# A change to a kernel

A Trainium2 kernel in raw Bass. Each change is traced through the code before it is run; then its result is given, and at the end why.

## The inputs

From the reference program:

~~~python
D_MODEL = 1024
BATCH = 1
SEQ = 256
DEPTH = 2
N_MIXERS = 2
SB_HEADS = 16
SB_HEAD_DIM = D_MODEL // SB_HEADS
Q_BLOCK = 128
RET_HEADS = 8
RET_QK_DIM = D_MODEL // RET_HEADS
RET_V_DIM = 2 * RET_QK_DIM
RET_CHUNK = 128
ROPE_BASE = 10000.0
N_EXPERTS = 16
N_GROUPS = 4
EXPERTS_PER_GROUP = N_EXPERTS // N_GROUPS
TOP_K = 2
D_EXPERT = D_MODEL // 2
N_SB = (DEPTH + 1) // 2
N_RET = DEPTH // 2
DEEPNORM_ALPHA = (2 * DEPTH) ** 0.25
DEEPNORM_BETA = (8 * DEPTH) ** -0.25
LN_EPS = 1e-5
DEPTH_2 = 1
SSM_WIDTH = D_MODEL // 2
SSM_GROUP = 16
SSM_GROUPS = SSM_WIDTH // SSM_GROUP
SSM_STATE = 64
DT_MIN = 1e-3
DT_MAX = 1e-1
ATTN_HEADS = 8
ATTN_KV_HEADS = 2
HEAD_DIM = 64
ATTN_WIDTH = ATTN_HEADS * HEAD_DIM
IDX_HEADS = 8
IDX_DIM = 32
TOPK_MAX = 256
ROPE_THETA = 10000.0
NEG_BIG = -1e30
PEER_HEADS = 8
PEER_KEYS = 128
PEER_EXPERTS = PEER_KEYS * PEER_KEYS
PEER_KEY_DIM = 128
PEER_TOPK = 16
PEER_CHUNK = 128
NORM_EPS = 1e-6
IN_WIDTH = sum(IN_SPLITS)
_drawn_inputs = setup_inputs
def setup_inputs(seed=0):
    out = dict(first_inputs(seed))
    for name, value in second_inputs(seed + 1).items():
        if name != "x":
            out[name + "_2"] = value
    return out
def setup_inputs(seed=0):
    import zlib
    import numpy as np
    out = dict(_drawn_inputs(seed))
    spreads = {}
    factors = {'ret_gn_g': 2.8,
     'a_re_2': 200.0,
     'norm_f_g_2': 22.945,
     'a_im_2': 30.376,
     'log_dt_2': 30.824,
     'b_re_2': 37.92,
     'b_im_2': 37.152,
     'c_re_2': 35.232,
     'c_im_2': 38.168}
    for name, (base, spread) in spreads.items():
        noise = np.random.default_rng([zlib.crc32(name.encode()), seed]).standard_normal(out[name].shape)
        drawn = base * np.exp(spread * noise) if base else spread * noise
        out[name] = __import__('jax').numpy.asarray(drawn.astype(out[name].dtype))
    for name, factor in factors.items():
        out[name] = (out[name] * factor).astype(out[name].dtype)
    return out
~~~

## The kernel

This version passes the check below. Parts that the changes do not touch are left out, as marked.

~~~python
from contextlib import ExitStack
import concourse.bass as bass
import numpy as np
from concourse import mybir
from concourse.alu_op_type import AluOpType as ALU
F32 = mybir.dt.float32
BF16 = mybir.dt.bfloat16
I32 = mybir.dt.int32
F32R = mybir.dt.float32r
U32 = mybir.dt.uint32
ACT = mybir.ActivationFunctionType
AX = mybir.AxisListType
P = 128
T = 256
TT = T // P
D = 1024
# ... lines 17 to 20 left out
DEPTH = 2
ALPHA = float((2 * DEPTH) ** 0.25)
# ... lines 23 to 26 left out
RET_HEADS = 8
RET_V = 2 * D // RET_HEADS
EXPERTS = 16
GROUPS = 4
PER_GROUP = EXPERTS // GROUPS
# ... lines 32 to 44 left out
MODS = 3 * KD
SPLIT_K = 2 * KD
# ... lines 47 to 53 left out
class Core:
    def __init__(self, nc, ctx, inputs):
        self.nc = nc
        self.ctx = ctx
        self.A = inputs
        self.fetched = 0
        self.bank = ctx.enter_context(nc.psum_tensor("bank", [P, 8, 512], F32))
        self.consts = self.sb("consts", [P, 7, P])
        self.ident = self.consts[:, 0, :]
        self.tri_neg = self.consts[:, 1, :]
        self.ones_neg = self.consts[:, 2, :]
        self.swap128 = self.consts[:, 3, :]
        self.swap64 = self.consts[:, 4, :]
        self.swap32 = self.consts[:, 5, :]
        self.iota = self.consts[:, 6, :]
        self.x = self.sb("x", [P, TT, D])
        self.landed = [nc.alloc_semaphore(f"landed{s}") for s in range(RING)]
        self.chunk_used = nc.alloc_semaphore("chunk_used")
        self.stored = nc.alloc_semaphore("stored")
        self.stage_sems = []
        self.loaded = nc.alloc_semaphore("consts_loaded")
        self.small_loaded = nc.alloc_semaphore("small_loaded")
    def sb(self, name, shape, dt=F32):
        return self.ctx.enter_context(self.nc.sbuf_tensor(name, shape, dt))
    def sem(self, name):
        self.stage_sems.append(self.nc.alloc_semaphore(name))
        return self.stage_sems[-1]
# ... lines 81 to 85 left out
    def __init__(self, eng, sem):
        self.eng, self.sem, self.n = eng, sem, 0
# ... lines 88 to 93 left out
    def do(self, ins):
        self.step(ins)
        self.settle()
# ... lines 97 to 103 left out
    K.fetched = max(K.fetched, upto)
def wait_chunk(pe, K, n):
    pe.wait_ge(K.landed[n % RING], 16 * (n // RING + 1))
def feature_product(pe, K, n, xT, bank0, slot=None, land=None):
# ... lines 108 to 116 left out
def token_product(pe, K, n, xT, banks, cols=COLS, kt=KD, start=True, stop=True):
    wait_chunk(pe, K, n)
    w = K.ring[:, n % RING, 0:kt * cols].rearrange("p (k c) -> p k c", k=kt)
    for tt in range(TT):
# ... lines 121 to 124 left out
class SplitProducts:
    Q = 4
    def __init__(self, K, scope, name, n0, x=None, x_done=False):
        split = lambda n, shape: scope.enter_context(K.nc.sbuf_tensor(f"{name}_{n}", [P] + shape, F32R))
        self.K, self.n0 = K, n0
        self.w_hi, self.w_lo = split("w_hi", [self.Q, KD * P]), split("w_lo", [self.Q, KD * P])
        self.x_done = x_done
        self.x_hi, self.x_lo = x or (split("x_hi", [KD, T]), split("x_lo", [KD, T]))
        self.hi_made, self.lo_made, self.used, self.x_high, self.x_low = (
            K.sem(f"{name}_{s}") for s in ("w_high", "w_low", "w_used", "x_high", "x_low"))
# ... lines 135 to 146 left out
    def high_quarter(self, act, n, q, by_columns):
        if q == 0:
            act.wait_ge(self.K.landed[n % RING], 16 * (n // RING + 1))
        done = self.Q * (n - self.n0) + q
# ... lines 151 to 154 left out
    def high(self, act, n, by_columns):
        for q in range(self.Q):
            self.high_quarter(act, n, q, by_columns)
    def low(self, pool, n, by_columns):
        for q in range(self.Q):
            pool.wait_ge(self.hi_made, self.Q * (n - self.n0) + q + 1)
            pool.tensor_tensor(self.shaped(self.w_lo, q, by_columns), self.quarter(n, q, by_columns),
                               self.shaped(self.w_hi, q, by_columns).bitcast(F32), ALU.subtract).then_inc(self.lo_made, 1)
    def feature_product(self, pe, n, bank0):
        if not self.x_done:
            pe.wait_ge(self.x_low, 1)
        for q in range(self.Q):
            pe.wait_ge(self.lo_made, self.Q * (n - self.n0) + q + 1)
            out = self.K.bank[:, bank0 + q // 2, (q % 2) * T:(q % 2 + 1) * T]
            high, low = (self.shaped(w, q, True) for w in (self.w_hi, self.w_lo))
# ... lines 170 to 176 left out
    def token_quarter(self, pe, n, q, banks, x=None, part=0, start=True, stop=True):
        x_hi, x_lo = x or (self.x_hi, self.x_lo)
        pe.wait_ge(self.lo_made, self.Q * (n - self.n0) + q + 1)
        high, low = (self.shaped(w, q, False) for w in (self.w_hi, self.w_lo))
        for tt in range(TT):
            for k2 in range(2):
                k, mine = 2 * q + k2, slice(tt * P, (tt + 1) * P)
# ... lines 184 to 187 left out
    def feature_step(self, pe, n, k, banks):
        if k == 0:
            pe.wait_ge(self.lo_made, self.Q * (n - self.n0 + 1))
        for q in range(self.Q):
            out = self.K.bank[:, banks[q], 0:T]
            high, low = (self.shaped(w, q, True)[:, k, :] for w in (self.w_hi, self.w_lo))
# ... lines 194 to 207 left out
    K.hT = sb("hT", [P, KD, T])
    K.mod = sb("mod", [P, 3 * D])
    K.ring = sb("ring", [P, RING, CHUNK])
    K.c_row = sb("c_row", [P, D])
    K.mods, K.mod_bias = sb("mods", [P, 4, MODS]), sb("mod_bias", [P, 4, MODS])
    K.ln_cols, K.cols = sb("ln_cols", [P, 2, 4, KD]), sb("cols", [P, 2, KD])
    K.router, K.router_b = sb("router", [P, KD, EXPERTS]), sb("router_b", [P, EXPERTS])
def split_buffers(K, scope):
    K.halves = scope.enter_context(K.nc.sbuf_tensor("halves", [P, 2, KD * T], F32R))
    K.x_hi, K.x_lo = (K.halves[:, i, :].rearrange("p (k t) -> p k t", k=KD) for i in range(2))
class Modulations:
    def __init__(self, K, scope, name, blocks, slots):
        self.K, self.blocks, self.slots = K, blocks, slots
        self.ring = scope.enter_context(K.nc.sbuf_tensor(f"{name}_mod_ring", [P, slots, D], F32))
        self.junk = K.mod[:, D:2 * D].bitcast(BF16).rearrange("p (b k) -> p b k", b=2)
        self.landed = [K.sem(f"{name}_mod_in{i}") for i in range(slots)]
        self.used = K.sem(f"{name}_mod_used")
# ... lines 225 to 239 left out
def norm_columns(dve, c, K, norm, row):
    c.do(dve.tensor_tensor(K.mods[:, row, 0:SPLIT_K], K.mods[:, row, 0:SPLIT_K], K.mod_bias[:, row, 0:SPLIT_K], ALU.add))
    shift, scale = (K.mods[:, row, i:SPLIT_K:2] for i in range(2))
# ... lines 243 to 245 left out
class GateRow:
    def __init__(self, K, name, row, banks):
        self.K, self.row, self.banks = K, row, banks
        self.column, self.diagonal, self.made, self.taken = (
            K.sem(f"{name}_gate_{s}") for s in ("column", "diagonal", "made", "taken"))
        self.diag = K.mod[:, 0:D].rearrange("p (k f) -> p k f", k=KD)
    def vector(self, dve):
        gate = self.K.mods[:, self.row, SPLIT_K:MODS]
        dve.tensor_tensor(gate, gate, self.K.mod_bias[:, self.row, SPLIT_K:MODS], ALU.add).then_inc(self.column, 1)
    def scalar_diagonal(self, act, ks=range(KD)):
        act.wait_ge(self.column, 1)
        for k in ks:
            gate = self.K.mods[:, self.row, SPLIT_K + k:SPLIT_K + k + 1]
# ... lines 259 to 264 left out
    def scalar_take(self, act):
        for i in range(2):
            act.wait_ge(self.made, i + 1)
            act.activation(self.K.mod[:, 2 * D + i * 512:2 * D + (i + 1) * 512], self.K.bank[:, self.banks + i, :], ACT.Copy,
                           scale=-1.0).then_inc(self.taken, 1)
# ... lines 270 to 272 left out
def turn_tokens(pe, K, h, h_ready, turned):
    for tt in range(TT):
# ... lines 275 to 278 left out
    last.then_inc(turned, 1)
def evacuate_turned(act, K, turned, evac):
    act.wait_ge(turned, 1)
    for b in range(4):
        act.activation(K.hT[:, 2 * b:2 * b + 2, :], K.bank[:, (6 + b) % 8, :].rearrange("p (k t) -> p k t", k=2),
                       ACT.Copy).then_inc(evac, 1)
def router_logits(pe, K, norm, tt):
    pe.wait_ge(norm.h_first, tt + 1)
    pe.wait_ge(norm.h_second, tt + 1)
    for k in range(KD):
# ... lines 289 to 302 stand in the diff
            pe.wait_ge(self.x_ready, 2 * tt + half + 1)
            for k in range(4 * half, 4 * half + 4):
                last = pe.transpose(self.K.bank[:, 4 + 2 * tt + half, k % 4 * P:(k % 4 + 1) * P],
                                    self.K.x[:, tt, k * P:(k + 1) * P], self.K.ident)
            last.then_inc(self.turned, 1)
    def scalar_std(self, act, tt):
        act.wait_ge(self.var_ready, tt + 1)
        act.activation(self.std[:, tt:tt + 1], self.mv[:, tt, 1:2], ACT.Sqrt, bias=self.eps[:]).then_inc(self.std_ready, 1)
    def scalar_take(self, act, tt):
        K, mine = self.K, slice(tt * P, (tt + 1) * P)
        act.wait_ge(self.turned, 2 * tt + 1)
        for k in range(4):
# ... lines 315 to 336 stand in the diff
        K, c, s = self.K, self.c, self.s
        dve.wait_ge(self.std_ready, tt + 1)
        c.do(dve.reciprocal(self.std[:, tt:tt + 1], self.std[:, tt:tt + 1]))
        for half in range(2):
            cols = slice(half * 512, (half + 1) * 512)
            dve.tensor_scalar(K.x[:, tt, cols], s[:, tt, cols], self.mv[:, tt, 0:1], self.std[:, tt:tt + 1], ALU.subtract,
                              ALU.mult).then_inc(self.x_ready, 1)
    def vector_take(self, dve, tt):
        K, c, mine = self.K, self.c, slice(tt * P, (tt + 1) * P)
        dve.wait_ge(self.turned, 2 * tt + 2)
        for k in range(4, KD):
            last = dve.tensor_scalar(K.hT[:, k, mine], K.bank[:, 5 + 2 * tt, (k - 4) * P:(k - 3) * P], K.cols[:, 0, k:k + 1],
                                     K.cols[:, 1, k:k + 1], ALU.mult, ALU.add)
        last.then_inc(self.h_second, 1)
        if self.split:
            for half in range(2):
                dve.wait_ge(self.x_high, 2 * tt + half + 1)
                ks = slice(4 * half, 4 * half + 4)
                c.step(dve.tensor_tensor(K.x_lo[:, ks, mine], K.hT[:, ks, mine], K.x_hi[:, ks, mine].bitcast(F32), ALU.subtract))
# ... lines 356 to 358 left out
def stick_breaking_stage(K):
# ... lines 360 to 363 left out
    with ExitStack() as stage:
# ... lines 365 to 376 left out
        with ExitStack() as scope, nc.Block() as block:
            products = SplitProducts(K, scope, "sb_in", n0, (K.x_hi, K.x_lo), True)
            c_in, small_in, c_wide, turned, cols_ready, h_raw, h_made, x_high, x_low, bias_ready, chain = (
# ... lines 380 to 458 left out
            def _(act):
# ... lines 460 to 473 left out
                for k in range(KD):
# ... lines 475 to 480 left out
                    act.activation(K.hT[:, k, :], K.hT[:, k, :], ACT.Identity,
                                   bias=K.mods[:, 0, 2 * k:2 * k + 1], scale=K.mods[:, 0, 2 * k + 1:2 * k + 2]).then_inc(h_made, 1)
# ... lines 483 to 587 left out
        with ExitStack() as scope, nc.Block() as block:
            s = scope.enter_context(nc.sbuf_tensor("sb_norm_s", [P, TT, D], F32))
            norm = LayerNorm(K, scope, "sb", s)
            gate = GateRow(K, "sb", 0, 4)
# ... lines 592 to 648 left out
def moe_stage(K, layer):
# ... lines 650 to 652 left out
    s_ = lambda s: K.sem(f"{name}_{s}")
    exp_ready, exp_made, group_ready, ranks_made, weights_ready, flag_ready = (
        s_(s) for s in ("exp_ready", "exp_made", "group", "ranks", "weights", "flag"))
    silu_done, prod_done, hidden_done, chain, spread, copied = (
        s_(s) for s in ("silu", "prod", "hidden", "dve", "spread", "copied"))
    with ExitStack() as stage:
        sb = lambda n, s, dt=F32: stage.enter_context(nc.sbuf_tensor(f"{name}_{n}", s, dt))
        with ExitStack() as dense:
            w_room = dense.enter_context(nc.sbuf_tensor(f"{name}_w_room", [P, EXPERTS * T], F32))
        y_hi = sb("y_hi", [P, GROUPS, D], F32R)
        with ExitStack() as dense:
            room = dense.enter_context(nc.sbuf_tensor(f"{name}_room", [P, EXPERTS * T], F32))
        slots_lo = sb("slots_lo", [P, KD, GROUPS * P], F32R)
        slots_hi = sb("slots_hi", [P, KD, GROUPS * P], F32R)
# ... lines 667 to 673 stand in the diff
        hot = sb("hot", [P, TT, GROUPS, P], F32R)
        hotT = sb("hotT", [P, GROUPS, T], F32R)
        eq = sb("eq", [P, TT, P])
        gated_s, hidden_s = sb("gated_s", [P, COLS]), sb("hidden_s", [P, COLS])
        slot_w = sb("slot_w", [P, EXPERTS])
        if norm.last:
            x_added, squared, hn_ready, hn_turned, hn_taken, gain_in = (
                s_(s) for s in ("x_added", "squared", "hn", "hn_turned", "hn_taken", "gain_in"))
            hn = room[:, 0:2 * D].rearrange("p (t d) -> p t d", t=TT)
            ss, rms_eps = sb("ss", [P, TT]), sb("rms_eps", [P, 1])
        Q = 4
        split = lambda n, shape: stage.enter_context(nc.sbuf_tensor(f"{name}_{n}", [P] + shape, F32R))
# ... lines 686 to 743 left out
        def weigh(dve, c):
# ... lines 745 to 755 left out
            dve.tensor_tensor(col[:, 4, :], top[:, :, 1], top[:, :, 0], ALU.subtract).then_inc(exp_ready, 1)
            c.settle()
            c.do(dve.tensor_copy(top_f[:], top_i[:]))
        def combine(dve, c):
# ... lines 760 to 763 left out
            for tt in range(TT):
                for m in range(2):
                    c.step(dve.tensor_scalar(pick[:, m, :], K.iota[:, 0:EXPERTS], top_f[:, tt, m:m + 1],
                                             col[:, 6 + m, tt:tt + 1], ALU.is_equal, ALU.mult))
# ... lines 768 to 775 stand in the diff
        def number(i, r):
            return r if i is None else PER_GROUP * i + (PER_GROUP + r)
        def chunk(i, r, m):
            if i is None:
                return max(3 * r - 1, 0) + m, 0
            return 3 * (PER_GROUP + r) - 1 + m, 3 * PER_GROUP * i
        def tensor_gathered(pe):
            pe.sem_inc(q_used, Q)
# ... lines 784 to 796 left out
            def spread_hot():
# ... lines 798 to 804 left out
                for g in range(GROUPS):
                    mine = slice(g * PER_GROUP, (g + 1) * PER_GROUP)
# ... lines 807 to 817 left out
            def up_product(i, r, m):
                def product(q, high, low):
                    for k in (2 * q, 2 * q + 1):
                        if i is None:
                            x_high, x_low = slots_hi[:, k, 0:P], slots_lo[:, k, 0:P]
                            if r == 0 and m == 0:
                                pe.wait_ge(slots_l, k + 1)
                        else:
                            x_high, x_low = (s[:, k, (i + 1) * P:(i + 2) * P] for s in (slots_hi, slots_lo))
# ... lines 827 to 837 left out
            def down_product(c, e, r):
                def product(q, high, low):
                    x_high, x_low = hid_hi[:, q * P:(q + 1) * P], hid_lo[:, q * P:(q + 1) * P]
# ... lines 841 to 876 left out
            pe.wait_ge(gate.taken, 2)
            def scatter(tt, dh, groups):
                for g in groups:
                    for n, half in enumerate((y_hi, y_lo)):
                        last = pe.matmul(K.bank[:, 2 * tt + dh, :], hotT[:, g, tt * P:(tt + 1) * P],
                                         half[:, g, dh * 512:(dh + 1) * 512], start=(g == 0 and n == 0),
                                         stop=(g == GROUPS - 1 and n == 1))
                if g == GROUPS - 1:
# ... lines 885 to 892 stand in the diff
            if not norm.last:
                for tt in range(TT):
                    norm.tensor_turn(pe, tt, 6 * tt)
        def scalar_gathered(act):
            def high(c, after=None):
                at = n0 + c[0]
                for q in range(Q):
                    if q == 0:
                        act.wait_ge(K.landed[at % RING], 16 * (at // RING + 1) if isinstance(c[1], int) else
                                    16 * (3 * PER_GROUP // RING) * c[2] + 16 * (at // RING + 1))
                    act.wait_ge(q_used, Q * c[1] + (Q * c[0] + q + 1))
                    act.activation(w_hi[:, q, :], K.ring[:, at % RING, q * CHUNK // Q:(q + 1) * CHUNK // Q],
                                   ACT.Copy).then_inc(hi_done, 1)
                    if after and q in after:
                        after[q]()
            def of(i, r, m):
                return chunk(i, r, m) + (i,)
            def hidden_high(e):
                act.wait_ge(turned, e)
                act.activation(hid_hi[:], K.bank[:, 4, :], ACT.Copy).then_inc(hid_h, 1)
            def silu_gate(i, r, e):
                c = chunk(i, r, 0)
                act.wait_ge(q_used, Q * c[1] + (Q * c[0] + 2 * Q))
# ... lines 916 to 925 stand in the diff
            act.wait_ge(exp_ready, 2)
            act.activation(col[:, 5, :], col[:, 4, :], ACT.Exp).then_inc(exp_made, 1)
            def take_hot():
                act.wait_ge(made, 1)
                act.activation(hotT[:].rearrange("p g t -> p (g t)"), K.bank[:, 4:6, :].rearrange("p b c -> p (b c)"),
                               ACT.Copy).then_inc(copied, 1)
            def experts(i):
                for r in range(PER_GROUP):
                    e = number(i, r)
                    if r == 0 and i is not None:
# ... lines 936 to 943 stand in the diff
                        high(of(i, r, 0), {0: lambda: gate.scalar_take(act)})
                    else:
                        high(of(i, r, 0))
                    after = {2: lambda: silu_gate(i, r, e)}
                    if i is not None or r:
# ... lines 949 to 954 stand in the diff
            experts(None)
            with act.Fori(0, GROUPS - 1) as i:
# ... lines 957 to 963 stand in the diff
                at = n0 + c[0]
                for q in range(Q):
                    dve.wait_ge(hi_done, Q * c[1] + (Q * c[0] + q + 1))
                    dve.tensor_tensor(w_lo[:, q, :], K.ring[:, at % RING, q * CHUNK // Q:(q + 1) * CHUNK // Q],
                                      w_hi[:, q, :].bitcast(F32), ALU.subtract).then_inc(lo_done, 1)
                    if after and q in after:
                        after[q]()
                dve.wait_ge(lo_done, Q * c[1] + (Q * c[0] + Q))
                dve.sem_inc(K.chunk_used, 1)
            def slots_low(k):
# ... lines 974 to 985 stand in the diff
            def make_hidden(i, r, e, c=None):
                c = c or chunk(i, r, 1)
                dve.wait_ge(q_used, Q * c[1] + (Q * c[0] + 2 * Q))
                dve.wait_ge(silu_done, e + 1)
                if i is not None or r:
                    dve.wait_ge(turned, e)
                w = slot_w[:, e:e + 1] if isinstance(e, int) else slot_w[:, bass.ds(e, 1)]
# ... lines 993 to 1000 left out
            def take_weights():
                dve.wait_ge(spread_w, 1)
                c_.do(dve.tensor_copy(slot_w[:], K.bank[:, 6, 0:EXPERTS]))
                dve.sem_inc(slot_taken, 1)
            def experts(i):
                for r in range(PER_GROUP):
                    e = number(i, r)
                    if r == 0 and i is not None:
                        low(chunk(i, -1, 2), {2: lambda: make_hidden(i, -1, PER_GROUP * i + (PER_GROUP - 1))})
# ... lines 1010 to 1028 stand in the diff
        gated, prod = room[:, 0:1024].rearrange("p (j c) -> p j c", j=2), room[:, 1024:2048].rearrange("p (c t) -> p c t", c=4)
        LOOPS = (EXPERTS - 2) // 2
        def tensor_dense(pe):
# ... lines 1032 to 1101 left out
        def vector_dense(dve, c):
# ... lines 1103 to 1119 left out
            dve.wait_ge(made, 1)
            dve.tensor_tensor(diag[:], K.bank[:, 1, 0:T].unsqueeze(1).to_broadcast([P, EXPERTS, T]),
                              K.ident[:, 0:EXPERTS].unsqueeze(2).to_broadcast([P, EXPERTS, T]),
                              ALU.mult).then_inc(wide_ready, 1)
            make_hidden(0, 0, n0 + 2)
            make_hidden(1, 1, n0 + 4)
# ... lines 1126 to 1131 stand in the diff
                affine_rows(sp, K, 2 * layer, g_row, b_row, rows_in)
                LOOPS = (n_end - n0 - RING) // RING
                assert K.fetched == n0 + RING and (n_end - n0) % RING == 0
# ... lines 1135 to 1146 left out
            def _(pool):
                pool.wait_ge(hot_ready, TT)
                for q in range(Q):
                    pool.wait_ge(hi_done, q + 1)
                    pool.tensor_tensor(w_lo[:, q, :], K.ring[:, n0 % RING, q * CHUNK // Q:(q + 1) * CHUNK // Q],
                                       w_hi[:, q, :].bitcast(F32), ALU.subtract).then_inc(first_lo, 1)
                pool.wait_ge(rows_in, 32)
                pool.wait_ge(calm, 1)
                pieces = [(tt, slice(c, c + 256)) for tt in range(TT) for c in range(0, D, 256)]
                for tt, cols in pieces:
                    pool.tensor_tensor(K.x[:, tt, cols], K.x[:, tt, cols], g_row[:, cols], ALU.mult).then_inc(scaled, 1)
# ... lines 1158 to 1163 stand in the diff
                    for k in range(KD):
                        last = pe.transpose(K.bank[:, 4 + 2 * tt + k // 4, k % 4 * P:(k % 4 + 1) * P],
                                            K.hT[:, k, tt * P:(tt + 1) * P], K.ident)
# ... lines 1167 to 1169 left out
                pe.matmul(K.bank[:, 1, 0:GROUPS], K.tri_neg, group[:, 0, :], start=True, stop=False)
# ... lines 1171 to 1173 left out
                pe.matmul(K.bank[:, 3, 0:GROUPS], K.ones_neg, group[:, 1, :], start=False, stop=True).then_inc(ranks_made, 1)
# ... lines 1175 to 1190 left out
            def _(act):
                def first_high(quarters):
                    for q in quarters:
                        act.activation(w_hi[:, q, :], K.ring[:, n0 % RING, q * CHUNK // Q:(q + 1) * CHUNK // Q],
                                       ACT.Copy).then_inc(hi_done, 1)
# ... lines 1196 to 1198 left out
                for n in range(4):
                    act.wait_ge(h_turned, n + 1)
                    act.activation(h_hi[:, n // 2, n % 2 * 512:(n % 2 + 1) * 512], K.bank[:, 4 + n, :], ACT.Copy).then_inc(h_high, 1)
                act.wait_ge(K.landed[n0 % RING], 16 * (n0 // RING + 1))
                first_high((0, 1, 2, 3))
                act.wait_ge(flag_ready, 1)
                fits = act.value_load(flag[0:1, 0:1])
                with act.If(fits):
# ... lines 1207 to 1217 stand in the diff
                        act.wait_ge(squared, 2 * tt + 1)
                        act.activation(ss[:, tt:tt + 1], ss[:, tt:tt + 1], ACT.Sqrt, scale=1.0 / D, bias=rms_eps[:]).then_inc(squared, 1)
                    for n in range(2 * TT):
                        tt, half = n // 2, n % 2
                        act.wait_ge(hn_turned, n + 1)
                        act.activation(K.hT[:, 4 * half:4 * half + 4, tt * P:(tt + 1) * P],
                                       K.bank[:, 4 + n, :].rearrange("p (k t) -> p k t", k=4), ACT.Copy).then_inc(hn_taken, 1)
            @block.vector
            def _(dve):
# ... lines 1227 to 1237 left out
                if norm.last:
                    norm.c.step(dve.memset(rms_eps[:], RMS_EPS))
                if not norm.last:
# ... lines 1241 to 1255 stand in the diff
                    for tt in range(TT):
                        dve.wait_ge(norm.std_ready, tt + 1)
                        norm.c.do(dve.reciprocal(norm.std[:, tt:tt + 1], norm.std[:, tt:tt + 1]))
                        norm.c.do(dve.scalar_tensor_tensor(norm.s[:, tt, :], norm.s[:, tt, :], norm.mv[:, tt, 0:1], g_row,
                                                           ALU.subtract, ALU.mult))
# ... lines 1261 to 1276 left out
def retention_stage(K):
# ... lines 1278 to 1280 left out
    s_ = lambda s: K.sem(f"ret_{s}")
    small_in, pos_in, turns_ready, trig_ready, chain = (s_(s) for s in ("small_in", "pos_in", "turns", "trig", "dve"))
    act_done, dve_done, swapped, rotated, wide = (s_(s) for s in ("act_done", "dve_done", "swapped", "rotated", "c_wide"))
    s_made, decayed, o_made, o_copied, gn_in, centred = (
        s_(s) for s in ("s_made", "decayed", "o_made", "o_copied", "gn_in", "centred"))
    var_ready, std_ready, out_ready, turned, x_high, x_low, rows_in = (
        s_(s) for s in ("var", "std", "out", "turned", "x_high", "x_low", "rows_in"))
    with ExitStack() as stage:
# ... lines 1289 to 1293 left out
        x_hi = sb("x_hi", [P, 2 * KD, T], F32R)
        with ExitStack() as early:
            decay = sb("decay", [P, RET_HEADS, 2 * P], scope=early)
        x_lo = sb("x_lo", [P, 2 * KD, T], F32R)
# ... lines 1298 to 1301 left out
        stats, mv, std = sb("stats", [P, RET_HEADS, TT, 6]), sb("mv", [P, RET_HEADS, TT, 2]), sb("std", [P, RET_HEADS, TT])
        eps = sb("eps", [P, 1])
        norm = LayerNorm(K, stage, "ret", qkT[:, 0:KD, :].rearrange("p (t k) c -> p t (k c)", t=TT), by_half=True)
        gate = GateRow(K, "ret", 2, 4)
# ... lines 1306 to 1591 left out
def rms_norm_turn_stage(K, name, gain, before=None, load=None, room=None, out=None):
    nc = K.nc
    row_in, chain, ss_ready, std_ready, h_ready, turned, evac = (
        K.sem(f"{name}_{s}") for s in ("row_in", "dve", "ss", "std", "h", "turned", "evac"))
    with ExitStack() as stage, nc.Block() as block:
        sb = lambda n, s: stage.enter_context(nc.sbuf_tensor(f"{name}_{n}", s, F32))
        room = sb("room", [P, 3 * D]) if room is None else room
# ... lines 1599 to 1642 left out
class Second:
    def __init__(self, K, scope, scan):
        self.K = K
        NT = S5_TILES
        sb = lambda n, s, scope=scope: scope.enter_context(K.nc.sbuf_tensor(n, s, F32))
        self.uT = sb("uT", [P, 4, T])
        self.qT = sb("qT", [P, 4, T])
        self.qiT = sb("qiT", [P, 2, T])
        self.kz = sb("kz", [P, 2, T])
        self.kiz = sb("kiz", [P, 4, T])
        self.vz = sb("vz", [P, 2, TT, P])
        self.wi = sb("wi", [P, TT, 8])
        self.yT = sb("ysT", [P, 4, T])
        self.yaT = sb("yaT", [P, 4, T])
        self.par, self.col = sb("s5_par", [P, 3, NT]), sb("s5_col", [P, 16, NT])
        self.c_in, self.c_parts = sb("s5_c_in", [P, 2, NT, 16]), sb("s5_c_parts", [P, 4, NT, 16])
        self.d_skip = sb("s5_d_skip", [P, 4])
        self.steps, self.quarter = sb("s5_steps", [P, T]), sb("s5_quarter", [P, 1])
        self.first_tables = sb("s5_tables_a", [P, NT * T])
        self.top, self.mx, self.total = sb("dsa_top", [P, 8]), sb("dsa_mx", [P, 2, 2]), sb("dsa_total", [P, 2, 2])
        self.ss, self.eps = sb("norm2_ss", [P, 2 * TT]), sb("norm2_eps", [P, 1])
        self.bz, self.cz = sb("s5_bz", [P, 2, NT, P], scan), sb("s5_cz", [P, 2, NT, P], scan)
        self.par_in, self.c_loaded, self.rope_in = (K.sem(f"second_{n}") for n in ("par_in", "c_in", "rope_in"))
        self.b_in = [K.sem(f"second_b_in{i}") for i in range(4)]
        self.rope = K.c_row[:].rearrange("p (a b t) -> p a b t", a=2, b=2)
    def more_tables(self, scope):
        self.last_tables = scope.enter_context(self.K.nc.sbuf_tensor("s5_tables_b", [P, S5_TILES * T], F32))
# ... lines 1670 to 1687 left out
def second_mixer_stage(K, S, queries):
    nc = K.nc
    NT = S5_TILES
    n_in, n_gates, n_glu, n_last, n_ssm, n_attn, n_out = (
        START[n] for n in ("in2", "gates", "w_glu", "last_gate", "ssm_up", "attn_up", "w_out2"))
    s_ = lambda s: K.sem(f"mix_{s}")
    unit_made, unit_taken, short_made, swapped, rotated, zeroed, chain = (
        s_(s) for s in ("unit_made", "unit_taken", "short_made", "swapped", "rotated", "zeroed", "dve"))
    angle_ready, angle_done, coef_ready, steps_ready, pool_chain, c_ready = (
        s_(s) for s in ("angle_ready", "angle_done", "coef", "steps", "pool", "c_ready"))
    abs_made = s_("abs")
    turns_made, frac_made, tab_done, bu_made, bu_used, s_ready, y_made, y_taken = (
        s_(s) for s in ("turns", "frac", "tab", "bu_made", "bu_used", "states", "y_made", "y_taken"))
    group_made, group_taken, gelu_done, sig_done, y_ready, gates_open, ssm_made, ssm_taken = (
        s_(s) for s in ("group_made", "group_taken", "gelu", "sig", "y_ready", "gates_open", "ssm_made", "ssm_taken"))
    idx_made, relu_done, score_ready, score_masked, pick_ready, pick_masked = (
        s_(s) for s in ("idx_made", "relu", "score", "score_masked", "pick", "pick_masked"))
    l_made, l_used, max_ready, exp_done, p_ready, p_turned, pT_ready, o_made, o_copied = (
        s_(s) for s in ("l_made", "l_used", "max", "exp", "p", "p_turned", "pT", "o_made", "o_copied"))
    attn_made, m_ready, m_turned, m_taken = (s_(s) for s in ("attn_made", "m", "m_turned", "m_taken"))
    out_made, x_added, squared, half_ready, std_made, norm_in, hn_ready, hn_turned, hn_high = (
        s_(s) for s in ("out_made", "x_added", "squared", "half_ready", "std", "norm_in", "hn", "hn_turned", "hn_high"))
# ... lines 1710 to 1718 left out
    bias = S.last_tables[:, 1792:2304].rearrange("p (t s) -> p t s", t=TT)
# ... lines 1720 to 1725 left out
    C = lambda i: S.col[:, i, :]
# ... lines 1727 to 2183 left out
            def take(n):
                dve.wait_ge(S.rope_in, 48)
                dve.wait_ge(y_made, 4 * n + 4)
                dve.scalar_tensor_tensor(S.yT[:, n, :], S.uT[:, n, :], S.d_skip[:, n:n + 1], K.bank[:, 4, 0:T],
                                         ALU.mult, ALU.add).then_inc(y_taken, 1)
# ... lines 2189 to 2389 left out
PK_HEADS = 8
PK = 128
TOP = 16
U_SLOTS = 3
V_SLOTS = 3
class ValueRoom:
    def __init__(self, K):
        self.K = K
    def row(self, scope, name, dt, width=D, side="right"):
        return scope.enter_context(self.K.nc.sbuf_tensor(f"peer_{name}", [P, width], dt, side=side))
# ... lines 2400 to 2409 left out
class ExpertKeys:
    HALVES = 3
    FIRST_LOWS = 1
    def __init__(self, K, stage, route):
        nc, self.K_A = K.nc, K.A
        self.H = stage.enter_context(nc.sbuf_tensor("H", [P, PK, T], F32))
        self.sel = stage.enter_context(nc.sbuf_tensor("sel", [P, 3, TT, P], F32))
        with ExitStack() as later:
            row = lambda n, w=D, dt=F32R: later.enter_context(nc.sbuf_tensor(f"peer_{n}", [P, w], dt))
# ... lines 2419 to 2508 left out
def peer_stage(K, first, scores, scores_scope, h_hi, h_lo, h_scope, over, stage, route, out):
    nc = K.nc
    s_ = lambda s: K.sem(f"peer_{s}")
# ... lines 2512 to 2520 left out
        s_(s) for s in ("v_hi", "v_lo", "v_used", "summed", "squared", "x_added", "h_ready", "gain_in"))
# ... lines 2522 to 2528 left out
    rest = as_row(h_lo[:])
# ... lines 2530 to 2533 left out
    ss, eps, warm = (route.enter_context(nc.sbuf_tensor(f"norm_f_{n}", [P, w], F32)) for n, w in (("ss", TT), ("eps", 1), ("warm", 1)))
# ... lines 2535 to 2537 left out
    turned, selT_done, a_ready, b_ready, g_made, g_used, taken, ones_made = (
        s_(s) for s in ("turned", "selT", "a_ready", "b_ready", "g_made", "g_used", "taken", "ones"))
# ... lines 2540 to 2642 left out
            def low(n, i, land, halves=range(2)):
                pool.wait_ge(u_in[i], land)
                for half in halves:
                    pool.wait_ge(hi_made, 2 * n + (half + 1))
                    b = (2 * i + half) % HALVES
                    pool.tensor_tensor(u_lo[:, b, :, :], u[:, i, KD // 2 * half:KD // 2 * (half + 1), :],
                                       u_hi[:, b, :, :].bitcast(F32), ALU.subtract).then_inc(lo_made, 1)
# ... lines 2650 to 2664 left out
            def high(n, i, land, gated):
                act.wait_ge(u_in[i], land)
                for half in range(max(HALVES - 2 * n, 0) if isinstance(n, int) else 0, 2):
                    act.wait_ge(halves_used, 2 * n + (half + 1))
                    b = (2 * i + half) % HALVES
                    act.activation(u_hi[:, b, :, :], u[:, i, KD // 2 * half:KD // 2 * (half + 1), :],
                                   ACT.Copy).then_inc(hi_made, 1)
                if not (isinstance(n, int) and n == 0):
                    gelu(n - 1, (i - 1) % U_SLOTS, gated)
# ... lines 2674 to 2833 left out
        K = Core(nc, ctx, inputs)
# ... lines 2835 to 2863 left out
    rows, cols = w.shape
# ... lines 2865 to 2868 left out
    rows, cols = w.shape
# ... lines 2870 to 2873 left out
    shift, scale, gate = (w[:, i * D:(i + 1) * D].reshape(4, KD, P, -1) for i in range(3))
# ... lines 2875 to 2900 left out
    before = np.exp((n + 1.0 + P - 1.0 - m) * lg)
# ... lines 2902 to 2975 left out
~~~

## The check

Each version is built for the chip and then run in the instruction-level simulator with its race detector on. The run must end, and the outputs must be finite and agree with the reference within bounds. A version can fail by a data race, a semaphore race, a deadlock, NaN or inf, wrong values, a read of memory that it has not written, or a refusal by the build. The simulator fills memory that was never written with NaN and refuses most reads of bytes that still belong to an earlier tile.

## Change 1, to the kernel above

~~~diff
--- before.py
+++ after.py
@@ -289,14 +289,15 @@
         pe.matmul(K.bank[:, 0, tt * EXPERTS:(tt + 1) * EXPERTS], K.hT[:, k, tt * P:(tt + 1) * P], K.router[:, k, :],
                   start=(k == 0), stop=(k == KD - 1))
 class LayerNorm:
-    def __init__(self, K, scope, name, s, split=False, last=False, by_half=False):
-        self.K, self.s, self.split, self.last, self.by_half = K, s, split, last, by_half
+    def __init__(self, K, scope, name, s, split=False, last=False, by_half=False, gated=False):
+        self.K, self.s, self.split, self.last, self.by_half, self.gated = K, s, split, last, by_half, gated
         sb = lambda n, shape: scope.enter_context(K.nc.sbuf_tensor(f"{name}_norm_{n}", shape, F32))
         self.stats, self.mv, self.std = sb("stats", [P, TT, 2, 6]), sb("mv", [P, TT, 2]), sb("std", [P, TT])
         self.eps = sb("eps", [P, 1])
         self.y_made, self.chain, self.var_ready, self.std_ready, self.x_ready, self.turned = (
             K.sem(f"{name}_norm_{n}") for n in ("y_made", "dve", "var", "std", "x_ready", "turned"))
-        self.h_first, self.h_second, self.x_high = (K.sem(f"{name}_norm_{n}") for n in ("h_first", "h_second", "x_high"))
+        self.h_first, self.h_second, self.x_high, self.x_low = (
+            K.sem(f"{name}_norm_{n}") for n in ("h_first", "h_second", "x_high", "x_low"))
     def tensor_turn(self, pe, tt, occupied=0):
         occupy(pe, self.K, 6, occupied)
         for half in range(2):
@@ -315,22 +316,51 @@
             last = act.activation(K.hT[:, k, mine], K.bank[:, 4 + 2 * tt, k * P:(k + 1) * P], ACT.Identity,
                                   bias=K.cols[:, 1, k:k + 1], scale=K.cols[:, 0, k:k + 1])
         last.then_inc(self.h_first, 1)
-        if self.split:
-            act.wait_ge(self.y_made, 2 * TT)
-            for half, ready in ((0, self.h_first), (1, self.h_second)):
-                act.wait_ge(ready, tt + 1)
-                ks = slice(4 * half, 4 * half + 4)
-                act.activation(K.x_hi[:, ks, mine], K.hT[:, ks, mine], ACT.Copy).then_inc(self.x_high, 1)
+    def scalar_affine(self, act, tt, half, done):
+        mine = slice(tt * P, (tt + 1) * P)
+        act.wait_ge(self.turned, 2 * tt + half + 1)
+        for k in range(4):
+            f = 4 * half + k
+            last = act.activation(self.K.hT[:, f, mine], self.K.bank[:, 4 + 2 * tt + half, k * P:(k + 1) * P], ACT.Identity,
+                                  bias=self.K.cols[:, 1, f:f + 1], scale=self.K.cols[:, 0, f:f + 1])
+        last.then_inc(done, 1)
+    def scalar_high(self, act, tt, half, ready):
+        ks, mine = slice(4 * half, 4 * half + 4), slice(tt * P, (tt + 1) * P)
+        act.wait_ge(ready, tt + 1)
+        act.activation(self.K.x_hi[:, ks, mine], self.K.hT[:, ks, mine], ACT.Copy).then_inc(self.x_high, 1)
+    def scalar_split(self, act):
+        self.scalar_std(act, 0)
+        self.scalar_affine(act, 0, 0, self.h_first)
+        act.wait_ge(self.y_made, 2 * TT)
+        self.scalar_high(act, 0, 0, self.h_first)
+        self.scalar_std(act, 1)
+        self.scalar_affine(act, 0, 1, self.h_second)
+        self.scalar_high(act, 0, 1, self.h_second)
+        self.scalar_affine(act, 1, 0, self.h_first)
+        self.scalar_high(act, 1, 0, self.h_first)
+        self.scalar_high(act, 1, 1, self.h_second)
+    def pool_lows(self, pool):
+        for half in range(2):
+            ks = slice(4 * half, 4 * half + 4)
+            pool.wait_ge(self.x_high, half + 1)
+            pool.tensor_tensor(self.K.x_lo[:, ks, 0:P], self.K.hT[:, ks, 0:P], self.K.x_hi[:, ks, 0:P].bitcast(F32),
+                               ALU.subtract).then_inc(self.x_low, 1)
     def start(self, dve):
         self.c = Chain(dve, self.chain)
         self.c.step(dve.memset(self.eps[:], LN_EPS))
-    def vector_half(self, dve, n, tt, half):
+    def vector_sum(self, dve, n, tt, half):
         K, c, s, cols = self.K, self.c, self.s, slice(half * 512, (half + 1) * 512)
         dve.wait_ge(self.y_made, n + 1)
-        c.do(dve.tensor_tensor(s[:, tt, cols], K.bank[:, 2 * (1 - half) + tt if self.by_half else 2 * tt + half, :], K.mod[:, 2 * D + half * 512:2 * D + (half + 1) * 512],
-                               ALU.mult))
-        c.do(dve.scalar_tensor_tensor(s[:, tt, cols], K.x[:, tt, cols], ALPHA, s[:, tt, cols], ALU.mult, ALU.add))
-        c.do(dve.bn_stats(self.stats[:, tt, half, :], s[:, tt, cols]))
+        y = K.bank[:, 2 * (1 - half) + tt if self.by_half else 2 * tt + half, :]
+        if not self.gated:
+            c.do(dve.tensor_tensor(s[:, tt, cols], y, K.mod[:, 2 * D + half * 512:2 * D + (half + 1) * 512], ALU.mult))
+            y = s[:, tt, cols]
+        c.do(dve.scalar_tensor_tensor(s[:, tt, cols], K.x[:, tt, cols], ALPHA, y, ALU.mult, ALU.add))
+    def vector_stats(self, dve, tt, half):
+        self.c.do(dve.bn_stats(self.stats[:, tt, half, :], self.s[:, tt, half * 512:(half + 1) * 512]))
+    def vector_half(self, dve, n, tt, half):
+        self.vector_sum(dve, n, tt, half)
+        self.vector_stats(dve, tt, half)
     def vector_var(self, dve, tt):
         dve.bn_aggr(self.mv[:, tt, :], self.stats[:, tt, :, :]).then_inc(self.var_ready, 1)
     def vector_norm(self, dve, tt):
@@ -667,7 +697,8 @@
         h_hi, h_lo = (K.halves[:, i, :].rearrange("p (t d) -> p t d", t=TT) for i in range(2))
         y_lo = K.halves[:].rearrange("p i c -> p (i c)").rearrange("p (g d) -> p g d", g=GROUPS)
         g_row, b_row = K.mod[:, D:2 * D], sb("b_row", [P, D])[:]
-        norm = LayerNorm(K, stage, name, room[:, 2 * D:4 * D].rearrange("p (t d) -> p t d", t=TT), split=(layer == 0), last=(layer == 1))
+        norm = LayerNorm(K, stage, name, room[:, 2 * D:4 * D].rearrange("p (t d) -> p t d", t=TT), split=(layer == 0), last=(layer == 1),
+                         gated=True)
         gate = GateRow(K, name, 2 * layer + 1, 2)
         rows_in, scaled, x_made, h_turned, h_high, h_made, calm, hot_ready, first_lo = (
             s_(s) for s in ("rows_in", "scaled", "x_made", "h_turned", "h_high", "h_made", "calm", "hot_ready", "first_lo"))
@@ -768,8 +799,8 @@
                 c.settle()
                 c.do(dve.tensor_tensor(comb[:, tt, 0:EXPERTS], pick[:, 0, :], pick[:, 1, :], ALU.add))
             dve.sem_inc(weights_ready, 1)
-        made, spread_w, slot_taken, wide_ready, gathered, slots_h, slots_l, y_low = (
-            s_(s) for s in ("made", "spread_w", "slot_taken", "wide", "gathered", "slots_h", "slots_l", "y_low"))
+        made, spread_w, slot_taken, wide_ready, gathered, slots_h, slots_l, y_low, y_gated = (
+            s_(s) for s in ("made", "spread_w", "slot_taken", "wide", "gathered", "slots_h", "slots_l", "y_low", "y_gated"))
         hi_done, lo_done, q_used, turned, hid_h, hid_l, taken = (
             s_(s) for s in ("hi", "lo", "q_used", "turned", "hid_h", "hid_l", "taken"))
         LAST_DOWN = n_end - 1 - n0
@@ -885,8 +916,8 @@
                     last.then_inc(norm.y_made, 1)
             for dh in range(2):
                 scatter(0, dh, range(GROUPS - 1))
-            pe.wait_ge(y_low, GROUPS)
             for dh in range(2):
+                pe.wait_ge(y_low, GROUPS + dh)
                 scatter(0, dh, (GROUPS - 1,))
             for dh in range(2):
                 scatter(1, dh, range(GROUPS))
@@ -916,10 +947,15 @@
                 if i is not None or r:
                     act.wait_ge(hidden_done, e)
                 act.activation(gated_s[:], K.bank[:, 0, :], ACT.Silu).then_inc(silu_done, 1)
-            def take(g, done):
-                act.wait_ge(q_used, done)
-                out = y_hi[:, g, :] if isinstance(g, int) else y_hi[:, bass.ds(g, 1), :].rearrange("p o d -> p (o d)")
+            def take(g):
+                act.wait_ge(y_gated, g + 1)
+                out = y_hi[:, bass.ds(g, 1), :].rearrange("p o d -> p (o d)")
                 act.activation(out, K.bank[:, 6:8, :].rearrange("p b c -> p (b c)"), ACT.Copy).then_inc(taken, 1)
+            def take_last():
+                for dh in range(2):
+                    act.wait_ge(y_gated, GROUPS + dh)
+                    act.activation(y_hi[:, GROUPS - 1, dh * 512:(dh + 1) * 512], K.bank[:, 6 + dh, :],
+                                   ACT.Copy).then_inc(taken, 1)
             for k in range(KD):
                 act.wait_ge(gathered, k + 1)
                 act.activation(slots_hi[:, k, :], K.bank[:, 2 + k % 6, :], ACT.Copy).then_inc(slots_h, 1)
@@ -936,8 +972,6 @@
                         high(of(i, -1, 2))
                     if r == 0 and i is None:
                         pass
-                    elif r == 1 and i is not None:
-                        high(of(i, r, 0), {1: lambda: take(i, Q * 3 * PER_GROUP * i + Q * (3 * PER_GROUP + 3))})
                     elif r == 2 and i is None:
                         high(of(i, r, 0), {q: lambda q=q: gate.scalar_diagonal(act, (2 * q, 2 * q + 1)) for q in range(Q)})
                     elif r == 3 and i is None:
@@ -949,6 +983,8 @@
                         after[1] = lambda: hidden_high(e)
                     else:
                         after[3] = lambda: take_hot()
+                    if r == 1 and i is not None:
+                        after[0] = lambda: take(i)
                     high(of(i, r, 1), after)
                     if r < PER_GROUP - 1 and (i is not None or r):
                         high(of(i, r, 2))
@@ -957,7 +993,7 @@
                 experts(i)
             high((LAST_DOWN - 1, 0, None))
             high((LAST_DOWN, 0, None), {1: lambda: hidden_high(EXPERTS)})
-            take(GROUPS - 1, Q * (LAST_DOWN + 2))
+            take_last()
         def vector_gathered(dve, c_):
             low_halves(dve, (1, 3))
             def low(c, after=None):
@@ -974,12 +1010,25 @@
                 dve.wait_ge(slots_h, k + 1)
                 dve.tensor_tensor(slots_lo[:, k, :], K.bank[:, 2 + k % 6, :], slots_hi[:, k, :].bitcast(F32),
                                   ALU.subtract).then_inc(slots_l, 1)
+            def gate_values(g):
+                dve.wait_ge(q_used, Q * 3 * PER_GROUP * g + Q * (3 * PER_GROUP + 3))
+                y = K.bank[:, 6:8, :].rearrange("p b c -> p (b c)")
+                dve.tensor_tensor(y, y, K.mod[:, 2 * D:3 * D], ALU.mult).then_inc(y_gated, 1)
             def take_low(g):
                 dve.wait_ge(taken, g + 1)
-                high, rest = (y[:, g, :] if isinstance(g, int) else y[:, bass.ds(g, 1), :].rearrange("p o d -> p (o d)")
-                              for y in (y_hi, y_lo))
+                high, rest = (y[:, bass.ds(g, 1), :].rearrange("p o d -> p (o d)") for y in (y_hi, y_lo))
                 dve.tensor_tensor(rest, K.bank[:, 6:8, :].rearrange("p b c -> p (b c)"), high.bitcast(F32),
                                   ALU.subtract).then_inc(y_low, 1)
+            def last_values():
+                dve.wait_ge(q_used, Q * (LAST_DOWN + 2))
+                for dh in range(2):
+                    y = K.bank[:, 6 + dh, :]
+                    dve.tensor_tensor(y, y, K.mod[:, 2 * D + dh * 512:2 * D + (dh + 1) * 512], ALU.mult).then_inc(y_gated, 1)
+                for dh in range(2):
+                    cols = slice(dh * 512, (dh + 1) * 512)
+                    dve.wait_ge(taken, GROUPS + dh)
+                    dve.tensor_tensor(y_lo[:, GROUPS - 1, cols], K.bank[:, 6 + dh, :], y_hi[:, GROUPS - 1, cols].bitcast(F32),
+                                      ALU.subtract).then_inc(y_low, 1)
             def hidden_low(e):
                 dve.wait_ge(hid_h, e)
                 dve.tensor_tensor(hid_lo[:], K.bank[:, 4, :], hid_hi[:].bitcast(F32), ALU.subtract).then_inc(hid_l, 1)
@@ -1010,19 +1059,23 @@
                     if r == 1 and i is None:
                         low(chunk(i, r, 0), {1: lambda: make_hidden(None, 0, 0)})
                     elif r == 1:
-                        low(chunk(i, r, 0), {2: lambda: take_low(i)})
+                        low(chunk(i, r, 0), {3: lambda: gate_values(i)})
                     elif r or i is not None:
                         low(chunk(i, r, 0))
-                    low(chunk(i, r, 1), {1: lambda: hidden_low(e)} if i is not None or r else {2: lambda: take_weights()})
+                    after = {1: lambda: hidden_low(e)} if i is not None or r else {2: lambda: take_weights()}
+                    if r == 1 and i is not None:
+                        after[2] = lambda: take_low(i)
+                    low(chunk(i, r, 1), after)
                     if r < PER_GROUP - 1 and (i is not None or r):
                         low(chunk(i, r, 2), {1: lambda: make_hidden(i, r, e)})
             experts(None)
             dve.sem_inc(calm, 1)
+            dve.wait_ge(gate.taken, 2)
             with dve.Fori(0, GROUPS - 1) as i:
                 experts(i)
             low((LAST_DOWN - 1, 0), {1: lambda: make_hidden(None, PER_GROUP - 1, EXPERTS - 1, (LAST_DOWN - 2, 0))})
             low((LAST_DOWN, 0), {1: lambda: hidden_low(EXPERTS)})
-            take_low(GROUPS - 1)
+            last_values()
         w_all = w_room[:].rearrange("p (e t) -> p e t", e=EXPERTS)
         diag = room[:].rearrange("p (e t) -> p e t", e=EXPERTS)
         hid = room[:, 2048:4096].rearrange("p (b k t) -> p b k t", b=2, k=4)
@@ -1126,6 +1179,11 @@
             with dve.Fori(0, LOOPS) as i:
                 for r in range(2):
                     make_hidden(2 * i + (2 + r), r, 6 * i + (n0 + 7 + 3 * r))
+            dve.wait_ge(gate.taken, 2)
+            for n in range(2 * TT):
+                dve.wait_ge(norm.y_made, n + 1)
+                y, half = K.bank[:, n, :], n % 2
+                c.do(dve.tensor_tensor(y, y, K.mod[:, 2 * D + half * 512:2 * D + (half + 1) * 512], ALU.mult))
         with nc.Block() as block:
             @block.sync
             def _(sp):
@@ -1158,6 +1216,8 @@
                 for n, (tt, cols) in enumerate(pieces):
                     pool.wait_ge(scaled, n + 1)
                     pool.tensor_tensor(K.x[:, tt, cols], K.x[:, tt, cols], b_row[:, cols], ALU.add).then_inc(x_made, 1)
+                if not norm.last:
+                    norm.pool_lows(pool)
             @block.tensor
             def _(pe):
                 for tt in range(TT):
@@ -1207,11 +1267,11 @@
                     scalar_gathered(act)
                 with act.Else():
                     scalar_dense(act)
-                for tt in range(TT):
-                    norm.scalar_std(act, tt)
-                    if not norm.last:
-                        norm.scalar_take(act, tt)
+                if not norm.last:
+                    norm.scalar_split(act)
                 if norm.last:
+                    for tt in range(TT):
+                        norm.scalar_std(act, tt)
                     for tt in range(TT):
                         act.wait_ge(x_added, tt + 1)
                         act.activation(norm.s[:, tt, :], K.x[:, tt, :], ACT.Square, accum_out=ss[:, tt:tt + 1]).then_inc(squared, 1)
@@ -1241,15 +1301,17 @@
                     norm_columns(dve, norm.c, K, 1, 2)
                 dve.wait_ge(x_made, 8)
                 dve.wait_ge(gate.taken, 2)
-                for tt in range(TT):
-                    norm.vector_half(dve, 2 * tt, tt, 0)
-                    if tt and not norm.last:
-                        norm.vector_take(dve, 0)
-                    norm.vector_half(dve, 2 * tt + 1, tt, 1)
-                    norm.vector_var(dve, tt)
-                    if not norm.last:
-                        norm.vector_norm(dve, tt)
+                for half in range(2):
+                    norm.vector_half(dve, half, 0, half)
+                norm.vector_var(dve, 0)
+                norm.vector_sum(dve, TT, 1, 0)
                 if not norm.last:
+                    norm.vector_norm(dve, 0)
+                norm.vector_stats(dve, 1, 0)
+                norm.vector_half(dve, TT + 1, 1, 1)
+                norm.vector_var(dve, 1)
+                if not norm.last:
+                    norm.vector_norm(dve, 1)
                     norm.vector_take(dve, 1)
                 if norm.last:
                     dve.wait_ge(rows_in, 64)
~~~

### Trace

1. The hunks in order:
   - LayerNorm gains `gated` and a semaphore `x_low`.
   - `scalar_take` loses its split half. New are `scalar_affine`, `scalar_high`, `scalar_split` (ACT: hT, x_hi, banks 4-6) and `pool_lows` (Pool: x_lo, tokens 0:128).
   - `vector_half` is divided into `vector_sum` and `vector_stats`.
   - `moe_stage` passes `gated=True` and adds the semaphore `y_gated`.
   - The scatter waits for `y_low` at GROUPS + dh.
   - ACT `take` moves to chunk (i,1,1) quarter 0, and `take_last` works by halves.
   - DVE gains `gate_values` and `last_values` on banks 6:8. `take_low` moves, and there is a new wait on `gate.taken`.
   - The dense path multiplies banks 0..3 by the gate.
   - Pool calls `pool_lows`, ACT calls `scalar_split`, and the DVE order of the norm changes.

2. Is the gating algebra right? The scatter is linear over slots and the gate depends on the feature column only. Multiplying `K.bank[:, 6:8, :]` by `K.mod[:, 2 * D:3 * D]` before the scatter therefore equals multiplying after it. The dense path multiplies bank n = 2*tt+half by columns of half n % 2, and `vector_sum` reads that same bank. Neither path is gated twice, since `if not self.gated` skips the old product.

3. Are the operands legal? The DVE reads one fp32 PSUM tensor and one SBUF tensor and writes fp32 PSUM. The PSUM page of the Trainium skill allows 4-byte VectorE writes and at most one PSUM tensor input. Pool touches only hT, x_hi and x_lo, all in SBUF.

4. Do the loop counts hold? With Q=4, `chunk(0,1,0)` is 14. `gate_values(0)` waits for q_used 4*15 = 60, which is the initial 4 plus 14 chunks (0..13). Chunk 13 is the last down product of the first group. ACT's high(14) quarter 3 already needs 4*14+4 = 60, so the DVE, at quarter 3 of low(14), cannot stall on anything later. It raises y_gated to 1. ACT in high(15), after quarter 0, waits for y_gated 1 and raises taken to 1. DVE in low(15), after quarter 2, waits for taken 1 and raises y_low to 1. ACT's quarter 1 and 2 callbacks come after `take`, and the DVE needs no later ACT work for it, so no cycle appears. i=1 gives 108 and y_gated 2, and i=2 gives 156 and 3.

5. Can PE overwrite banks 6:8 before the later `take_low`? The first down product of the next group belongs to chunk 16, after chunk 15. PE's wait on `y_low` sits in left-out lines. The count per group is unchanged, so a wait placed there still means the same event.

6. The last group: `y_gated` goes 4, 5 from `last_values`, `take_last` waits for GROUPS + dh = 4, 5, and taken becomes 4, 5. `last_values` then waits for 4, 5, and y_low becomes 4, 5. `scatter(0, dh, (3,))` reads only columns of half dh, so 4 and 5 cover dh 0 and 1. `scatter(1, ...)` follows both. The DVE may write bank 7 while ACT reads bank 6: different banks, no collision.

7. Is the gate row there before the read? ACT's `scalar_take` is in `experts(None)` r == 3, and `dve.wait_ge(gate.taken, 2)` precedes the DVE loop. ACT reaches that point without needing DVE work past `experts(None)`. The dense path has the same wait, and each product is settled by `c.do`. How `c` is counted across the two branches stands in left-out lines.

8. DVE norm order: y_made waits 1, 2, 3, 4 with (tt, half) = (0,0), (0,1), (1,0), (1,1), as the scatter emits them. `vector_norm(0)` waits for std_ready 1. ACT gives it first, after var 1. Then ACT waits for turned 1, which comes from `x_ready` 1. `scalar_std(1)` comes after y_made 4 and turned 1, both independent of std 2. No deadlock there.

9. x_hi and x_lo lie in `halves`, as does y_lo. ACT writes x_hi only after `act.wait_ge(self.y_made, 2 * TT)`. Pool writes x_lo only after x_high 1 or 2, later still. x_high is raised by ACT alone in the order (0,0), (0,1), (1,0), (1,1). Pool uses 1, 2 and the DVE uses 3, 4, and the tokens are disjoint.

10. Who raises `h_second` now? Before, the DVE alone did, in `vector_take(0)` and `vector_take(1)`. Now `self.scalar_affine(act, 0, 1, self.h_second)` raises it from ACT, and `norm.vector_take(dve, 1)` raises it from the DVE with `last.then_inc(self.h_second, 1)`. ACT then runs `scalar_high(act, 0, 1, self.h_second)`, whose wait is `act.wait_ge(ready, 0 + 1)`. Either increment can bring the value to 1.

11. Is the DVE increment held until after ACT's? Walk back from it: `vector_take(1)` waits for turned 4. PE raises that after x_ready 3 and 4, from `vector_norm(1)`, which waits for std_ready 2. ACT gives std_ready 2 in `scalar_std(act, 1)`, which is issued before `scalar_affine(act, 0, 1, ...)`. PE's tt=1 transposes go to banks 6 and 7 and wait for nothing from ACT's affine on bank 5; `occupy` is left out, but its printed arguments name no semaphore. No DVE wait on `x_high` comes before the increment, as those stand after it.

12. So after std_ready 2, ACT's four activations of (0,1) and the chain reciprocal, two DVE norms, PE transposes, four DVE products run unordered. In likely timing ACT is earlier, but nothing orders it. If the DVE came first, wait 1 would be met by it and ACT would read hT[4:8, 0:128] behind its own unfinished writes; issue order is not completion order. The wait for 2 in `scalar_high(1, 1)` needs both increments and is sound. `h_first` is raised by ACT only, so its counts are determined.

13. Weighing: the gating protocol, the banks and the aliasing of `halves` all close on printed waits, apart from what steps 5, 7 and 11 leave to left-out lines. What remains is `h_second`, shared by two engines with a threshold of 1 between unordered increments. The usual schedule would still produce right numbers, so a race detector is what meets this fault. The forecast is a semaphore race, in the layer-0 norm, on either path of the `If`.

Verdict before the run: it fails with a semaphore race (chance of passing: 14 in 100).

### Result

The version failed with a semaphore race.

~~~text
SemaphoreRace: DVE (I-5265) increments semaphore 179:moe0_norm_h_second from 1 to 2 and is not ordered after Activation (I-4530)'s wait for it >= 1, which can be met by Activation (I-4528) (incremented it to 1) and also by this update: on hardware the wait may pass after either.
~~~

## Trying a fix

Steps 10 to 12 found it: I-4528 is ACT's increment from `scalar_affine(act, 0, 1, self.h_second)`, I-4530 the wait in `scalar_high`, I-5265 the DVE's increment in `vector_take(dve, 1)`. A DVE wait for count 1 must order its increment after ACT's counted one.

~~~diff
--- before.py
+++ after.py
@@ -1313,4 +1313,5 @@
                 if not norm.last:
                     norm.vector_norm(dve, 1)
+                    dve.wait_ge(norm.h_second, 1)
                     norm.vector_take(dve, 1)
                 if norm.last:
~~~

Only ACT can meet the DVE's new wait, and the DVE's own increment follows it, so value 1 always means ACT's tile. ACT reaches its increment on `var_ready`, `turned` 2 and `y_made`, all supplied before this wait, so no cycle appears. `h_first` and `x_high` are raised by ACT alone. The remaining risk is a later fault in the wait on `y_low` or the chain counts, which rest on left-out lines; a pass is likely. Chance of passing: 88 in 100.

The patched version passed the check.

The run confirms that the new DVE wait closes the race and adds no deadlock; the patched version was not run on a chip. It cures the fault and keeps the change. Given up is the overlap of the DVE's products in `vector_take(dve, 1)` with ACT's affine of (0, 1). The "must order" in the text before the patch is too strong: ordering the DVE's increment after ACT's wait would also do, and a semaphore of ACT's own, made in `LayerNorm`, would separate the counts too. Ordering the DVE's increment after ACT's wait was not run.

## Why change 1 failed

An increment that a wait does not count is safe when ordered after that wait, or after the increments that it counted. The message states the first way, and the patched version passes by the second. Before the change the DVE alone raised `h_second`, in program order.

On a chip an early DVE increment would let ACT's Copy read `hT` without waiting for its own affine to complete. The VectorE page of the Trainium skill measures stale same-engine reads, for ScalarE only through an accumulator output. Whether the DVE would ever come first here, and whether this read would be stale, was not run.

The trace in hindsight. The forecast before the first run was right, and steps 10 and 11 decided it. Recounted: `chunk(0,1,0)` is 14, the gate waits are 60, 108 and 156, and `y_gated`, `taken` and `y_low` end at 5. Step 5 rested on left-out PE waits, step 7 on the left-out chain counting, step 11 on `occupy`. The patched version leaves the gating, `take_last` and `pool_lows` as they are and passed, which settles the doubts of steps 5 and 7 for the simulator under this check, on the path of the `If` that the run took; which path that was is not printed.

To carry over. When part of a producer's work moves to another engine but keeps incrementing the old semaphore, list every incrementer and check each wait below the final count: the other engine's increment must be ordered after that wait, or after the increments that the wait counts, or be unable to meet it.
